# Two-layer block with pooling, top-k attention and memory branches in split fp32

A Trainium2 kernel in Tile, and a series of changes to it. Each change is traced through the code, then its result is given.

Each of two layers normalises x, projects it with fp32 operands split into rounded high and low F32R parts, and sums three matmuls per product in PSUM. The layer then runs a memory-attention branch, a windowed-pooling branch and a top-128 block-masked attention branch, gates and merges them, and adds the result to x. Most intermediates are 2 KiB tiles of the single tag `s2`, whose slot count is `N_S2`. Most weights pass through the tags `wraw`, `whi` and `wlo`, and matmul results through the PSUM tags `pj`, `at`, `tr` and `pv`. Waits follow the tiles that each instruction reads and writes, with `issue_after` adding chosen orderings, and a slot returns only when every access to its tile is done.

## The inputs

The reference program's inputs, by name, type and shape:

~~~text
x: float32 [1, 512, 1024]
mem: float32 [1, 256, 1024]
norm_g: float32 [2, 1024]
w_in: float32 [2, 1024, 7752]
pool_w: float32 [2, 4, 128, 128]
pool_scale: float32 [2, 512]
mem_norm_g: float32 [2, 1024]
w_mem_kv: float32 [2, 1024, 1024]
w_branch: float32 [2, 3, 512, 1024]
w_out: float32 [2, 1024, 1024]
rel_bias: float32 [32, 8]
final_g: float32 [1024]
~~~

## The kernel

This version passes the check below.

~~~python
from contextlib import ExitStack
import numpy as np
import concourse.bass as bass
import concourse.tile as tile
from concourse import mybir
from concourse.masks import make_identity
from concourse._compat import with_exitstack
F32 = mybir.dt.float32
F32R = mybir.dt.float32r
AF = mybir.ActivationFunctionType
ALU = mybir.AluOpType
AX = mybir.AxisListType
PSUM = bass.MemoryType.PSUM
DRAM = bass.MemoryType.DRAM
P = 128
D = 1024
S = 512
M = 256
DEPTH = 2
KT = D // P
H = 8
DH = 64
MH = 4
TOPK = 128
NQ = S // P
EPS = 1e-6
NEG = -1e30
TAKEN = -3e38
ATTN_SCALE = 64 ** -0.5
IDX_W_SCALE = (64 ** -0.5) * (8 ** -0.5)
MEM_SCALE = 128 ** -0.5
NREL = 640
C_PU, C_PZ, C_AQ, C_AK, C_AV, C_AZ = 0, 512, 1024, 1536, 2048, 2560
C_IQ, C_IK, C_MQ, C_MZ, C_G = 3072, 3584, 3656, 4168, 4680
TILED = (("iq", C_IQ, 4), ("mq", C_MQ, 4), ("pu", C_PU, 4), ("aq", C_AQ, 4), ("ak", C_AK, 4),
         ("mz", C_MZ, 4), ("pz", C_PZ, 4), ("az", C_AZ, 4), ("g0", C_G, 8), ("g1", C_G + 1024, 8),
         ("g2", C_G + 2048, 8))
TILE_AT = {}
_n = 0
for _name, _c, _k in TILED:
    TILE_AT[_name] = _n
    _n += _k
N_TILED = _n
G_NORM, G_MEM, G_POOL, G_FINAL = 0, 8, 16, 40
@with_exitstack
def kernel_body(
    ctx: ExitStack,
    tc: tile.TileContext,
    xT: bass.AP,
    memT: bass.AP,
    small: bass.AP,
    w_tiled: bass.AP,
    w_idx: bass.AP,
    w_av: bass.AP,
    w_pool: bass.AP,
    w_mk: bass.AP,
    w_mv: bass.AP,
    w_br: bass.AP,
    w_out: bass.AP,
    rel_bias: bass.AP,
    onehot: bass.AP,
    out: bass.AP,
):
    nc = tc.nc
    V, A, G, T = nc.vector, nc.scalar, nc.gpsimd, nc.tensor
    cpool = ctx.enter_context(tc.tile_pool(name="cpool", bufs=1))
    keep = ctx.enter_context(tc.tile_pool(name="keep", bufs=1))
    wpool = ctx.enter_context(tc.tile_pool(name="wpool", bufs=3))
    work = ctx.enter_context(tc.tile_pool(name="work", bufs=2))
    dram = ctx.enter_context(tc.tile_pool(name="dram", bufs=1, space=DRAM))
    psum = ctx.enter_context(tc.tile_pool(name="psum", bufs=1, space=PSUM))
    count = [0]
    on_pe, on_pool, on_act, on_dve, on_sp = [], [], [], [], []
    def matmul(*a, **kw):
        on_pe[:] = [T.matmul(*a, **kw)]
    def behind_pe():
        return tc.issue_after(on_pe[0].ins)
    def nm(base):
        count[0] += 1
        return f"{base}_{count[0]}"
    N_S2 = 51
    SH1, PUMP1, PUMP2 = 0, 2, 9
    IQ_AT = (2, 3)
    MS = (2, 4, 5)
    def s2(base, dt=F32, shape=(P, S)):
        return work.tile(list(shape), dt, tag="s2", name=nm(base), bufs=N_S2)
    def wide(base):
        return work.tile([P, 1280], F32, tag="wide", name=nm(base), bufs=3)
    def small_tile(base, shape, dt=F32, bufs=6):
        return work.tile(list(shape), dt, tag=base, name=nm(base), bufs=bufs)
    PSUM_BUFS = {"pj": 3, "at": 2, "tr": 2, "pv": 1}
    def bank(tag, shape=(P, S)):
        return psum.tile(list(shape), F32, tag=tag, name=nm(tag), bufs=PSUM_BUFS[tag])
    def pj():
        return bank("pj")
    ident = cpool.tile([P, P], F32, tag="ident", name="ident")
    make_identity(nc, ident)
    ones = cpool.tile([P, 1], F32, tag="ones", name="ones")
    G.memset(ones, 1.0)
    mhalf = cpool.tile([P, 4], F32, tag="mhalf", name="mhalf")
    G.memset(mhalf, -0.5)
    warm = cpool.tile([P, 4], F32, tag="warm", name="warm")
    mask0 = cpool.tile([P, P], F32, tag="mask0", name="mask0")
    G.memset(mask0, 0.0)
    G.memset(mask0[0:64, 64:128], NEG)
    gains = cpool.tile([P, 48], F32, tag="gains", name="gains")
    edge = cpool.tile([P, 4, 16], F32, tag="edge", name="edge")
    for g in range(4):
        w = 2 << g
        for t in range(16):
            G.memset(edge[:, g, t:t + 1], float(np.float32(w) / np.float32(min(t + 1, w))))
    h_hi = [keep.tile([P, S], F32R, tag=f"hh{k}", name=f"hh{k}") for k in range(KT)]
    h_lo = [keep.tile([P, S], F32R, tag=f"hl{k}", name=f"hl{k}") for k in range(KT)]
    mem_row = cpool.tile([P, M], F32, tag="mem_row", name="mem_row")
    mem_col = cpool.tile([P, 4], F32, tag="mem_col", name="mem_col")
    pool_share = [0, 0]
    def sub_lo(out_lo, src, hi):
        pool_share[0] += pool_share[1]
        eng = V
        if pool_share[0] >= 4:
            pool_share[0] -= 4
            eng = G
        eng.tensor_sub(out_lo, src, hi)
    def split(hi, lo, src):
        A.copy(hi, src)
        return V.tensor_sub(lo, src, hi)
    def split_scaled(hi, lo, src, scale):
        on_act[:] = [A.mul(hi, src, scale)]
        return V.scalar_tensor_tensor(lo, src, scale, hi.bitcast(F32), op0=ALU.mult, op1=ALU.subtract)
    def chunk(src, n=1024, eng=None):
        raw = wpool.tile([P, 1024], F32, tag="wraw", name=nm("wraw"), bufs=3)
        nc.sync.dma_start(raw[:, :n], src)
        hi = wpool.tile([P, 1024], F32R, tag="whi", name=nm("whi"), bufs=4)
        lo = wpool.tile([P, 1024], F32R, tag="wlo", name=nm("wlo"), bufs=4)
        A.copy(hi[:, :n], raw[:, :n])
        if eng is None:
            sub_lo(lo[:, :n], raw[:, :n], hi[:, :n])
        else:
            eng.tensor_sub(lo[:, :n], raw[:, :n], hi[:, :n])
        return hi, lo
    def chunk_dma(src, n=1024):
        hi = wpool.tile([P, 1024], F32R, tag="whi", name=nm("whi"), bufs=4)
        lo = wpool.tile([P, 1024], F32R, tag="wlo", name=nm("wlo"), bufs=4)
        G.dma_start(hi[:, :n], src)
        A.mul(lo[:, :n], hi[:, :n].bitcast(F32), -1.0)
        G.dma_start(lo[:, :n], src, accum_op=ALU.add)
        return hi, lo
    def mm3(ps, w_hi, w_lo, r_hi, r_lo, start, stop):
        matmul(ps, w_hi, r_hi, start=start, stop=False)
        matmul(ps, w_hi, r_lo, start=False, stop=False)
        matmul(ps, w_lo, r_hi, start=False, stop=stop)
    def mm3v(ps, t_hi, t_lo, w_hi, w_lo, start, stop):
        matmul(ps, t_hi, w_hi, start=start, stop=False)
        matmul(ps, t_hi, w_lo, start=False, stop=False)
        matmul(ps, t_lo, w_hi, start=False, stop=stop)
    def project(c, r_hi, r_lo, nk=KT, off=0, m=P, c0=0, n=S, out=None):
        hi, lo = c
        ps = pj() if out is None else out
        for k in range(nk):
            a = slice(off + k * m, off + k * m + m)
            mm3(ps[:m, :n], hi[:, a], lo[:, a], r_hi[k][:, c0:c0 + n], r_lo[k][:, c0:c0 + n],
                k == 0, k == nk - 1)
        return ps
    def tiled(l, name, i, c0=0, n=S, out=None):
        return project(chunk_dma(w_tiled[l, TILE_AT[name] + i]), h_hi, h_lo, c0=c0, n=n, out=out)
    def square_sums(col, sq, nb, start, stop):
        for b in range(nb):
            matmul(col[:, b:b + 1], sq[:, b * P:(b + 1) * P], ones, start=start and b == 0, stop=stop,
                     skip_group_check=True)
    def rstd_cols(col, nb, r):
        v = small_tile("rs_v", [P, 4])
        V.tensor_scalar(v[:, :nb], col[:, :nb], 1.0 / D, EPS, op0=ALU.mult, op1=ALU.add)
        on_pool[:] = [G.tensor_tensor(r[:, :nb], v[:, :nb], mhalf[:, :nb], op=ALU.pow)]
    def spread(r, nb):
        pb = bank("at")
        for b in range(nb):
            matmul(pb[:, b * P:(b + 1) * P], r[:, b:b + 1].to_broadcast([P, P]), ident,
                     start=True, stop=True)
        return pb
    def norm_add(sums, k, xk, n=S, apart=KT - 1):
        sq = s2("sq")[:, :n]
        on_act[:] = [A.activation(sq, xk, AF.Square)]
        last = on_act[0]
        if k not in (0, apart):
            last = V.tensor_add(sums[0], sums[0], sq)
        else:
            sums.append(sq)
        return last
    def norm_cols(sums, nb=NQ):
        col = bank("tr")
        for i, sq in enumerate(sums):
            square_sums(col, sq, nb, i == 0, i == len(sums) - 1)
        r = small_tile("rs_r", [P, 4])
        rstd_cols(col, nb, r)
        return r
    def norm_x(l, x, pb):
        for k in range(KT):
            hf = s2("hf")
            g = 20 * l + G_NORM + k
            V.scalar_tensor_tensor(hf, x[k], gains[:, g:g + 1], pb, op0=ALU.mult, op1=ALU.mult)
            A.copy(h_hi[k], hf)
            V.tensor_sub(h_lo[k], hf, h_hi[k])
    def load_mem(ks=range(0, KT, 2)):
        ms = []
        for k in ks:
            t = s2("mem", shape=(P, 2, M))
            on_sp[:] = [nc.sync.dma_start(t, memT[k * P:(k + 2) * P, :].rearrange("(a p) m -> p a m", p=P))]
            ms.append(t)
        return ms
    def mem_parts(l, m, k):
        hi = s2("memh", F32R, (P, 2, M))
        lo = s2("meml", F32R, (P, 2, M))
        for a in range(2):
            g = 20 * l + G_MEM + k + a
            on_dve[:] = [split_scaled(hi[:, a, :], lo[:, a, :], m[:, a, :], gains[:, g:g + 1])]
        return [hi[:, 0, :], hi[:, 1, :]], [lo[:, 0, :], lo[:, 1, :]]
    def mem_k(l, h, mh, ml, c, banks):
        if h % 2 == 0:
            banks.append(pj())
        project(c, mh, ml, n=M, out=banks[-1][:, h % 2 * M:h % 2 * M + M])
    def mem_k_norm(banks):
        fs = []
        for ps in banks:
            fs.append(s2("mkf", shape=(P, 2, M)))
            V.tensor_mul(fs[-1], ps.rearrange("p (a m) -> p a m", a=2),
                         mem_row[:, None, :].to_broadcast([P, 2, M]))
        return fs
    def mem_k_end(fs):
        mk = []
        for f in fs:
            hi = s2("mkh", F32R, (P, 2, M))
            lo = s2("mkl", F32R, (P, 2, M))
            split(hi, lo, f)
            mk += [(hi[:, 0, :], lo[:, 0, :]), (hi[:, 1, :], lo[:, 1, :])]
        return mk
    def mem_v(l, c, b, mh, ml, part, pv):
        hi, lo = part
        for a in range(2):
            k = 2 * c + a
            w = slice(a * 512, a * 512 + 512)
            tk = slice(b * P, b * P + P)
            mm3v(pv[b], mh[k][:, tk], ml[k][:, tk], hi[:, w], lo[:, w], k == 0, k == KT - 1)
    def mem_v_end(pv):
        mv = []
        for b in range(2):
            hi = s2("mvh", F32R)
            lo = s2("mvl", F32R)
            split_scaled(hi, lo, pv[b], mem_col[:, b:b + 1])
            mv.append((hi, lo))
        return mv
    nc.scalar.dma_start(gains, small)
    A.activation(warm, mhalf, AF.Square)
    raw, hi, lo = (wpool.tile([P, 1024], t, tag=g, name=nm(g), bufs=n)
                   for t, g, n in ((F32, "wraw", 3), (F32R, "whi", 4), (F32R, "wlo", 4)))
    mem0, mh, ml = [], [], []
    for i in range(2):
        c = slice(i * 512, (i + 1) * 512)
        mem0 += load_mem((4 * i,))
        nc.sync.dma_start(raw[:, c], w_mk[0, 0, :, c])
        mem0 += load_mem((4 * i + 2,))
        for k in (4 * i, 4 * i + 2):
            a, b = mem_parts(0, mem0[k // 2], k)
            mh += a
            ml += b
            if k == 4 * i:
                A.copy(hi[:, c], raw[:, c])
                V.tensor_sub(lo[:, c], raw[:, c], hi[:, c])
    first = [(hi, lo)]
    with tc.issue_after(on_sp[0].ins), tc.issue_after(on_act[0].ins), tc.issue_after(on_dve[0].ins):
        first += [chunk(w_mk[0, 1], eng=V)]
    sq = []
    for k in range(0, KT, 2):
        sq.append(s2("sq", shape=(P, 2, M)))
        G.tensor_mul(sq[-1], mem0[k // 2], mem0[k // 2])
        if k > 0:
            G.tensor_add(sq[0], sq[0], sq[-1])
    x = [s2("x") for _ in range(KT)]
    def load_x(*ks):
        for k in ks:
            last = nc.sync.dma_start(x[k], xT[k * P:(k + 1) * P, :])
        return tc.issue_after(last.ins)
    sums = []
    with load_x(0, 1):
        first.append(chunk(w_mk[0, 2], eng=V))
        behind = load_x(2, 3, 4)
    for k in range(3):
        norm_add(sums, k, x[k])
    with behind, tc.issue_after(on_act[0].ins):
        first.append(chunk(w_mk[0, 3], eng=V))
        behind = load_x(5, 6, 7)
    for k in range(3, 7):
        last = norm_add(sums, k, x[k])
    norm_add(sums, 7, x[7])
    banks, pv = [], [pj(), bank("pv")]
    mem_k(0, 0, mh, ml, first[0], banks)
    for h in (1, 2):
        with behind_pe():
            mem_k(0, h, mh, ml, first[h], banks)
    with behind_pe():
        col = bank("tr")
        for a in range(2):
            square_sums(col, sq[0][:, a, :], 2, a == 0, a == 1)
    with behind, tc.issue_after(last.ins), tc.issue_after(on_act[0].ins):
        rstd_cols(col, 2, mem_col)
        parts_v = [chunk(w_mv[0, c], eng=V) for c in range(2)]
    with behind_pe():
        mem_k(0, 3, mh, ml, first[3], banks)
    with behind_pe():
        r = norm_cols(sums)
    with behind_pe():
        mem_v(0, 0, 0, mh, ml, parts_v[0], pv)
    with behind_pe():
        pb = spread(r, NQ)
    with behind_pe():
        V.tensor_copy(mem_row, spread(mem_col, 2)[:, :M])
    with behind_pe():
        mem_v(0, 0, 1, mh, ml, parts_v[0], pv)
    mkf = mem_k_norm(banks)
    with tc.issue_after(on_pool[0].ins):
        parts_v += [chunk(w_mv[0, c], eng=G) for c in (2, 3)]
    with behind_pe():
        for c in range(1, 4):
            for b in range(2):
                mem_v(0, c, b, mh, ml, parts_v[c], pv)
    norm_x(0, x, pb)
    mk = mem_k_end(mkf)
    mv = mem_v_end(pv)
    bias_one = dram.tile([H, NREL], F32, name="bias_one")
    bias_row = dram.tile([H, P, NREL], F32, name="bias_row")
    x1 = dram.tile([D, S], F32, name="x1")
    def bias_heads():
        oh = wide("oh")[:32, :NREL]
        br = wide("br")[:H, :NREL]
        rb = small_tile("rb", [32, H], bufs=1)
        nc.sync.dma_start(oh, onehot)
        nc.sync.dma_start(rb, rel_bias)
        for i in range(2):
            c = slice(i * 320, (i + 1) * 320)
            ps = bank("at")
            matmul(ps[:H, :320], rb, oh[:, c], start=True, stop=True)
            A.copy(br[:, c], ps[:H, :320])
        nc.sync.dma_start(bias_one, br)
    def bias_rows():
        for h in range(H):
            nc.sync.dma_start(bias_row[h], bass.AP(tensor=bias_one.tensor, offset=bias_one.offset + h * NREL,
                                                   ap=[[0, P], [1, NREL]]))
    def rel_tile(h):
        e = s2("rel")
        nc.sync.dma_start(e, bass.AP(tensor=bias_row.tensor, offset=bias_row.offset + h * P * NREL + 127,
                                     ap=[[NREL - 1, P], [1, 512]]))
        return e
    background = []
    def pump(n, behind):
        n = min(n, len(background))
        if n:
            with tc.issue_after(behind.ins):
                for _ in range(n):
                    background.pop(0)()
    for l in range(DEPTH):
        pool_share[1] = 1
        ps = project(chunk_dma(w_idx[l], 8 * 72), h_hi, h_lo, m=72)
        ik_hi = s2("ikh", F32R)
        ik_lo = s2("ikl", F32R)
        for o in (0, 64):
            A.copy(ik_hi[o:o + 64, :], ps[0:64, :])
            V.tensor_sub(ik_lo[o:o + 64, :], ps[0:64, :], ik_hi[0:64, :])
        iw_row = s2("iwr")
        A.mul(iw_row[0:8, :], ps[64:72, :], IDX_W_SCALE)
        iw = small_tile("iw", [P, 3, 8], bufs=2)
        pt = bank("tr")
        for b in range(3):
            T.transpose(pt[:, b * 8:b * 8 + 8], iw_row[0:8, (b + 1) * P:(b + 2) * P], ident[0:8, 0:8])
        V.tensor_copy(iw.rearrange("p a b -> p (a b)"), pt[:, :24])
        def stack_pair(ps, n, scale=None):
            out2 = []
            for e in range(2):
                t = s2("stk", F32R)
                a, b = slice(64 * e, 64 * e + 64), slice(64 - 64 * e, 128 - 64 * e)
                if scale is None:
                    A.copy(t[a, :n], ps[a, :n])
                    V.tensor_sub(t[b, :n], ps[a, :n], t[a, :n])
                else:
                    A.mul(t[a, :n], ps[a, :n], scale)
                    V.scalar_tensor_tensor(t[b, :n], ps[a, :n], scale, t[a, :n].bitcast(F32),
                                           op0=ALU.mult, op1=ALU.subtract)
                out2.append(t)
            return out2
        iq = []
        for i in range(4):
            iq += stack_pair(tiled(l, "iq", i, c0=P, n=S - P, out=bank("at") if i in IQ_AT else None), S - P)
        vt = []
        pv = [pj(), pj(), pj(), bank("pv")]
        def values(c, i, part):
            hi, lo = part
            b, a = divmod(i, 2)
            k = 2 * c + a
            w = slice(a * 512, a * 512 + 512)
            tk = slice(b * P, b * P + P)
            mm3v(pv[b], h_hi[k][:, tk], h_lo[k][:, tk], hi[:, w], lo[:, w], k == 0, k == KT - 1)
        score = {}
        def index_score(qb, h):
            n = (qb + 1) * P
            if h == 0:
                score[qb] = s2("acc")
            acc = score[qb][:, :n]
            ps = bank("at")
            q = iq[h][:, (qb - 1) * P:qb * P]
            matmul(ps[:, :n], q, ik_hi[:, :n], start=True, stop=False)
            matmul(ps[:, :n], q, ik_lo[:, :n], start=False, stop=True)
            r = s2("relu")
            A.activation(r[:, :n], ps[:, :n], AF.Relu)
            w = iw[:, qb - 1, h:h + 1]
            if h == 0:
                V.tensor_scalar(acc, r[:, :n], w, None, op0=ALU.mult)
            else:
                V.scalar_tensor_tensor(acc, r[:, :n], w, acc, op0=ALU.mult, op1=ALU.add)
            if h == 7:
                G.memset(acc[0:64, n - 64:n], NEG)
        part = chunk_dma(w_av[l, 0])
        for i in range(8):
            values(0, i, part)
        if l == 0:
            bias_heads()
        for qb in range(1, NQ):
            part = chunk_dma(w_av[l, qb])
            for h in range(8):
                index_score(qb, h)
                values(qb, h, part)
        for b in range(NQ):
            t2 = []
            for g in range(2):
                t = s2("v", F32R, (P, 4, P))
                src = pv[b][:, g * 256:(g + 1) * 256].rearrange("p (h d) -> p h d", d=DH)
                A.copy(t[:, :, 0:64], src)
                V.tensor_sub(t[:, :, 64:128], src, t[:, :, 0:64])
                t2.append(t)
            vt.append(t2)
        def topk_round(qb, r):
            n = (qb + 1) * P
            a = score[qb]
            m8 = small_tile("m8", [P, 8])
            V.max(m8, a[:, :n])
            V.match_replace(out=a[:, :n], in_to_replace=m8, in_values=a[:, :n], imm_value=TAKEN)
        def mask_of(qb):
            n = (qb + 1) * P
            a = score[qb]
            V.tensor_scalar(a[:, :n], a[:, :n], TAKEN, NEG, op0=ALU.not_equal, op1=ALU.mult)
            G.memset(a[0:64, n - 64:n], NEG)
        for r in range(TOPK // 8):
            for qb in (1, 2, 3):
                background.append(lambda qb=qb, r=r: topk_round(qb, r))
        for qb in (1, 2, 3):
            background.append(lambda qb=qb: mask_of(qb))
        def to_keys(col_of, kb, qbs, col0, hi, lo):
            pt = bank("tr")
            for i, qb in enumerate(qbs):
                T.transpose(pt[:, i * P:(i + 1) * P], col_of(qb, kb), ident)
            n = len(qbs) * P
            A.copy(hi[:, col0:col0 + n], pt[:, :n])
            V.tensor_sub(lo[:, col0:col0 + n], pt[:, :n], hi[:, col0:col0 + n])
        def parts(base):
            return (work.tile([P, 1408], F32R, tag="pth", name=nm(base + "h"), bufs=2),
                    work.tile([P, 1408], F32R, tag="ptl", name=nm(base + "l"), bufs=2))
        y, yh, yl = {}, {}, {}
        mqs, pms, mps = {}, {}, {}
        def mq_tile(h):
            hi = s2("mqh", F32R)
            lo = s2("mql", F32R)
            mqs[h] = hi, lo
            return split(hi, lo, tiled(l, "mq", h, out=bank("at") if h == 0 else None))
        def mem_soft(h):
            mq_hi, mq_lo = mqs.pop(h)
            st = small_tile("mst", [P, 4, 4], bufs=4)
            pms[h] = []
            for g in range(2):
                ps = bank("at")
                for a in range(2):
                    tk = slice((2 * g + a) * P, (2 * g + a + 1) * P)
                    o = ps[:, a * M:(a + 1) * M]
                    matmul(o, mq_hi[:, tk], mk[h][0], start=True, stop=False)
                    matmul(o, mq_hi[:, tk], mk[h][1], start=False, stop=False)
                    matmul(o, mq_lo[:, tk], mk[h][0], start=False, stop=True)
                V.tensor_reduce(st[:, 0, 2 * g:2 * g + 2], ps.rearrange("p (a m) -> p a m", a=2),
                                op=ALU.max, axis=AX.X)
                V.tensor_scalar(st[:, 1, 2 * g:2 * g + 2], st[:, 0, 2 * g:2 * g + 2], -MEM_SCALE, None,
                                op0=ALU.mult)
                pp = s2("pm")
                for a in range(2):
                    i = 2 * g + a
                    A.activation(pp[:, a * M:(a + 1) * M], ps[:, a * M:(a + 1) * M], AF.Exp,
                                 bias=st[:, 1, i:i + 1], scale=MEM_SCALE, accum_out=st[:, 2, i:i + 1])
                V.reciprocal(st[:, 3, 2 * g:2 * g + 2], st[:, 2, 2 * g:2 * g + 2])
                for a in range(2):
                    i = 2 * g + a
                    V.tensor_scalar(pp[:, a * M:(a + 1) * M], pp[:, a * M:(a + 1) * M],
                                    st[:, 3, i:i + 1], None, op0=ALU.mult)
                    pms[h].append(pp[:, a * M:(a + 1) * M])
        def mem_turn(h):
            pm = pms.pop(h)
            hi, lo = parts("pm")
            for mb in range(2):
                to_keys(lambda qb, kb: pm[qb][:, kb * P:(kb + 1) * P], mb, range(NQ), mb * S, hi, lo)
            mps[h] = hi, lo
        def mem_mix(h):
            hi, lo = mps.pop(h)
            ps = bank("pv")
            for mb in range(2):
                w = slice(h * P, h * P + P)
                c = slice(mb * S, mb * S + S)
                mm3(ps, mv[mb][0][:, w], mv[mb][1][:, w], hi[:, c], lo[:, c], mb == 0, mb == 1)
            t = s2("ym")
            A.copy(t, ps)
            y["m", h] = t
        pw = s2("pw", shape=(P, 4, P))
        nc.sync.dma_start(pw, w_pool[l].rearrange("p (g d) -> p g d", g=4))
        pw_hi = s2("pwh", F32R, (P, 4, P))
        pw_lo = s2("pwl", F32R, (P, 4, P))
        A.copy(pw_hi, pw)
        G.tensor_sub(pw_lo, pw, pw_hi)
        pools, pls = {}, {}
        def pool_tile(g):
            ps = tiled(l, "pu", g)
            u = wide("pu")
            G.memset(u[:, 0:16], 0.0)
            A.copy(u[:, 16:16 + S], ps)
            uw = s2("uw")
            A.mul(uw, ps, float(2 << g))
            cur = u
            step = 1
            for i in range(g + 1):
                nxt = wide("ps")
                if i < g:
                    G.memset(nxt[:, 0:16], 0.0)
                G.tensor_add(nxt[:, 16:16 + S], cur[:, 16:16 + S], cur[:, 16 - step:16 + S - step])
                cur = nxt
                step *= 2
            G.tensor_mul(cur[:, 16:32], cur[:, 16:32], edge[:, g, :])
            d = s2("pd")
            G.tensor_sub(d, cur[:, 16:16 + S], uw)
            pools[g] = d
        def pool_split(g):
            hi = s2("plh", F32R)
            lo = s2("pll", F32R)
            pls[g] = hi, lo
            split_scaled(hi, lo, pools.pop(g), 1.0 / (2 << g))
        def pool_mix(g):
            hi, lo = pls.pop(g)
            ps = bank("pv")
            mm3(ps, pw_hi[:, g, :], pw_lo[:, g, :], hi, lo, True, True)
            t = s2("yp")
            A.mul(t, ps, gains[:, 20 * l + G_POOL + g:20 * l + G_POOL + g + 1])
            y["p", g] = t
        def z_tile(b, i):
            ps = tiled(l, b + "z", i)
            t = s2("z")
            A.activation(t, ps, AF.Tanh, scale=0.5)
            V.scalar_tensor_tensor(t, t, 1.0, ps, op0=ALU.add, op1=ALU.mult)
            V.tensor_mul(t, t, y.pop((b, i)))
            yh[b, i] = s2("yh", F32R)
            yl[b, i] = s2("yl", F32R)
            return split_scaled(yh[b, i], yl[b, i], t, 0.5)
        acc, gate = {}, {}
        mg_hi, mg_lo = {}, {}
        def gate_tile(bi, j):
            ps = tiled(l, f"g{bi}", j)
            s = s2("sg")
            A.activation(s, ps, AF.Tanh, scale=0.5)
            gate[bi, j] = s
        def branch_tile(bi, jp):
            b = "pam"[bi]
            c = chunk(w_br[l, bi, jp])
            for a in range(2):
                j = 2 * jp + a
                s = gate.pop((bi, j))
                ps = project(c, [yh[b, i] for i in range(4)], [yl[b, i] for i in range(4)], nk=4, off=a * 512)
                last = V.scalar_tensor_tensor(s, s, 1.0, ps, op0=ALU.add, op1=ALU.mult)
                if j not in acc:
                    acc[j] = s
                else:
                    G.tensor_add(acc[j], acc[j], s)
            return last
        def merge(j):
            mg_hi[j] = s2("mgh", F32R)
            mg_lo[j] = s2("mgl", F32R)
            split_scaled(mg_hi[j], mg_lo[j], acc[j], 0.5)
        def branch_units(bi):
            out = []
            for jp in range(4):
                out += [lambda j=2 * jp + a: gate_tile(bi, j) for a in range(2)]
                out.append(lambda jp=jp: branch_tile(bi, jp))
            return out
        qs, khs, kls = {}, {}, {}
        def q_pair(i):
            qs[2 * i], qs[2 * i + 1] = stack_pair(tiled(l, "aq", i), S, ATTN_SCALE)
        def k_pair(i):
            ps = tiled(l, "ak", i)
            for e in range(2):
                kh = s2("kh", F32R)
                kl = s2("kl", F32R)
                a, b = slice(64 * e, 64 * e + 64), slice(64 - 64 * e, 128 - 64 * e)
                A.copy(kh[a, :], ps[a, :])
                A.copy(kh[b, :], ps[a, :])
                V.tensor_sub(kl[a, :], ps[a, :], kh[a, :])
                V.tensor_sub(kl[b, :], ps[a, :], kh[a, :])
                khs[2 * i + e], kls[2 * i + e] = kh, kl
        probs, pts = {}, {}
        Q_COL = (0, 128, 384, 768)
        def bias_of(h):
            rel = rel_tile(h)
            p = wide("p")
            for qb in range(NQ):
                n = (qb + 1) * P
                mb = mask0 if qb == 0 else score[qb]
                G.tensor_add(p[:, Q_COL[qb]:Q_COL[qb] + n], rel[:, 512 - n:512], mb[:, :n])
            probs[h] = p
        def soft(h, qbs):
            p = probs[h]
            st = small_tile("ast", [P, 3, 4], bufs=6)
            for qb in qbs:
                n = (qb + 1) * P
                nn = max(n, 256)
                ps = bank("at")
                q = qs[h][:, qb * P:(qb + 1) * P]
                matmul(ps[:, :nn], q, khs[h][:, :nn], start=True, stop=False)
                matmul(ps[:, :nn], q, kls[h][:, :nn], start=False, stop=True)
                pq = p[:, Q_COL[qb]:Q_COL[qb] + n]
                V.tensor_tensor_reduce(out=pq, in0=ps[:, :n], in1=pq, op0=ALU.add, op1=ALU.min,
                                       scale=-1.0, scalar=3e38, accum_out=st[:, 0, qb:qb + 1])
                A.activation(pq, pq, AF.Exp, bias=st[:, 0, qb:qb + 1], scale=-1.0,
                             accum_out=st[:, 1, qb:qb + 1])
                V.reciprocal(st[:, 2, qb:qb + 1], st[:, 1, qb:qb + 1])
                V.tensor_scalar(pq, pq, st[:, 2, qb:qb + 1], None, op0=ALU.mult)
        KEY_COL = (0, 512, 896, 1152)
        def turn(h, kbs):
            p = probs[h]
            if h not in pts:
                pts[h] = parts("pt")
                for t in pts[h]:
                    G.memset(t[:, 1152:1280].bitcast(F32), 0.0)
            hi, lo = pts[h]
            def col_of(qb, kb):
                c = Q_COL[qb] + kb * P
                return p[:, c:c + P]
            for kb in kbs:
                to_keys(col_of, kb, range(kb, NQ), (0, 512, 896, 1280)[kb], hi, lo)
        def mix(h):
            hi, lo = pts.pop(h)
            ps = bank("pv")
            e = h % 2
            for kb in range(NQ):
                q0 = min(kb, 2) * P
                w = vt[kb][h // 4][:, h % 4, :]
                for part in (hi, lo):
                    matmul(ps[:, q0:S], w, part[:, KEY_COL[kb]:KEY_COL[kb] + S - q0],
                             start=kb == 0 and part is hi, stop=kb == NQ - 1 and part is lo)
            if e == 0:
                y["a", h // 2] = s2("ya")
            t = s2("yt")
            a, b = slice(64 * e, 64 * e + 64), slice(64 - 64 * e, 128 - 64 * e)
            A.copy(t[a, :], ps[b, :])
            V.tensor_add(y["a", h // 2][a, :], ps[a, :], t[a, :])
        pool_share[1] = SH1
        units, after = [], {}
        for i in range(4):
            units += [lambda i=i: mq_tile(i), lambda i=i: pool_tile(3 - i)]
            for n, f in ((MS[0], lambda i=i: mem_soft(i)), (MS[1], lambda i=i: mem_turn(i)), (MS[2], lambda i=i: mem_mix(i)),
                         (4, lambda i=i: pool_split(3 - i)), (6, lambda i=i: pool_mix(3 - i))):
                after.setdefault(2 * i + n, []).append(f)
        units += [lambda b=b, i=i: z_tile(b, 3 - i if b == "p" else i) for b in "mp" for i in range(4)]
        for n, u in enumerate(units):
            for f in after.get(n, ()):
                f()
            last = u()
            if last:
                pump(PUMP1, last)
        if l == 0:
            bias_rows()
        for f in branch_units(0):
            last = f()
            if last:
                pump(PUMP2, last)
        q_pair(0)
        k_pair(0)
        while background:
            background.pop(0)()
        bias_of(0)
        pool_share[1] = 0
        fill = branch_units(2)
        def filler(i, pair):
            if i % 2 == 0 and i < 6:
                pair(i // 2 + 1)
            elif fill:
                fill.pop(0)()
        for i in range(H + 1):
            if i < H:
                soft(i, (0, 1))
                if i + 1 < H:
                    bias_of(i + 1)
            filler(i, q_pair)
            if i < H:
                soft(i, (2, 3))
            if i > 1:
                mix(i - 2)
            if i > 0:
                turn(i - 1, (0, 1))
            filler(i, k_pair)
            if i > 0:
                turn(i - 1, (2, 3))
        filler(H + 1, None)
        mix(H - 1)
        while fill:
            fill.pop(0)()
        for i in range(4):
            z_tile("a", i)
        if l + 1 < DEPTH:
            mh, ml = [], []
            for i, m in enumerate(load_mem()):
                a, b = mem_parts(l + 1, m, 2 * i)
                mh += a
                ml += b
        for jp in range(4):
            for a in range(2):
                gate_tile(1, 2 * jp + a)
            branch_tile(1, jp)
            for a in range(2):
                merge(2 * jp + a)
        x = []
        sums, first = [], []
        src = xT if l == 0 else x1
        for j in range(KT):
            x.append(s2("x"))
            nc.sync.dma_start(x[j], src[j * P:(j + 1) * P, :])
        mg = [mg_hi[k] for k in range(KT)], [mg_lo[k] for k in range(KT)]
        if l + 1 < DEPTH:
            for j in range(KT):
                ps = project(chunk(w_out[l, j]), *mg)
                V.tensor_add(x[j], x[j], ps)
                nc.scalar.dma_start(x1[j * P:(j + 1) * P, :], x[j])
                norm_add(sums, j, x[j], apart=None)
            banks = []
            mem_k(l + 1, 0, mh, ml, chunk(w_mk[l + 1, 0], eng=G), banks)
            c1, c2 = (chunk(w_mk[l + 1, h], eng=G) for h in (1, 2))
            with behind_pe():
                r = norm_cols(sums)
            with behind_pe():
                mem_k(l + 1, 1, mh, ml, c1, banks)
            with behind_pe():
                pb = spread(r, NQ)
            norm_x(l + 1, x, pb)
            mem_k(l + 1, 2, mh, ml, c2, banks)
            mem_k(l + 1, 3, mh, ml, chunk(w_mk[l + 1, 3], eng=G), banks)
            mk = mem_k_end(mem_k_norm(banks))
            pv = [pj(), bank("pv")]
            for c in range(4):
                part = chunk(w_mv[l + 1, c], eng=G)
                for b in range(2):
                    mem_v(l + 1, c, b, mh, ml, part, pv)
            mv = mem_v_end(pv)
    sums = {0: [], 1: []}
    def last_tile(j, c, halves):
        c0, n = halves[0] * 256, len(halves) * 256
        ps = project(c, *mg, c0=c0, n=n)
        xj = x[j][:, c0:c0 + n]
        V.tensor_add(xj, xj, ps[:, :n])
        for i in halves:
            norm_add(sums[i], counts[i], x[j][:, i * 256:i * 256 + 256], 256)
            counts[i] += 1
        A.mul(xj, xj, gains[:, G_FINAL + j:G_FINAL + j + 1])
    def finish(half, r):
        c = slice(half * 256, half * 256 + 256)
        pb = spread(r, 2)
        if half == 0:
            pbs = s2("pbs")
            A.copy(pbs[:, :256], pb[:, :256])
        for k in (0, 2, 6, 4):
            o = s2("o", shape=(P, 2, 256))
            for a in range(2):
                if k == 6 and half == 0:
                    G.tensor_mul(o[:, a, :], x[k + a][:, c], pbs[:, :256])
                else:
                    V.tensor_mul(o[:, a, :], x[k + a][:, c], pb[:, :256])
            nc.sync.dma_start(out[k * P:(k + 2) * P, c].rearrange("(a p) t -> p a t", p=P), o)
    counts = [0, 0]
    for j in range(KT - 3):
        last_tile(j, chunk(w_out[l, j]), (0, 1))
    tail = [(j, chunk(w_out[l, j])) for j in range(KT - 3, KT)]
    for j, c in tail:
        last_tile(j, c, (0,))
    last_tile(*tail[2], (1,))
    r = norm_cols(sums[0], 2)
    last_tile(*tail[1], (1,))
    finish(0, r)
    last_tile(*tail[0], (1,))
    finish(1, norm_cols(sums[1], 2))
def _bucket_onehot():
    rel = np.arange(NREL) - 511
    n = np.abs(rel)
    large = 8 + (np.log(np.maximum(n, 1).astype(np.float32) / np.float32(8)) / np.float32(np.log(128.0))
                 * np.float32(8)).astype(np.int32)
    b = np.where(rel > 0, 16, 0) + np.where(n < 8, n, np.minimum(large, 15))
    return (np.arange(32)[:, None] == b[None, :]).astype(np.float32)
def kernel(x, mem, norm_g, w_in, pool_w, pool_scale, mem_norm_g, w_mem_kv, w_branch, w_out, rel_bias,
           final_g):
    import concourse.bacc as bacc
    from concourse.bass_utils import run_bass_kernel_spmd
    def arr(a):
        return np.ascontiguousarray(np.asarray(a))
    x, mem, norm_g, w_in, pool_w, pool_scale, mem_norm_g, w_mem_kv, w_branch, w_out, rel_bias, final_g = (
        np.asarray(a) for a in (x, mem, norm_g, w_in, pool_w, pool_scale, mem_norm_g, w_mem_kv, w_branch,
                                w_out, rel_bias, final_g))
    L = DEPTH
    def cols(w, c, n, k):
        t = w[:, :, c:c + n * P].reshape(L, k, P, n, P).transpose(0, 3, 2, 1, 4)
        return t.reshape(L, n, P, k * P)
    def rows(w):
        return w.reshape(L, 4, 2, P, 512).transpose(0, 1, 3, 2, 4).reshape(L, 4, P, 1024)
    def per_part(g):
        return g.reshape(-1, P).T
    arrays = {
        "xT": arr(x[0].T),
        "memT": arr(mem[0].T),
        "small": arr(np.concatenate(
            [per_part(g) for l in range(L) for g in (norm_g[l], mem_norm_g[l], pool_scale[l])]
            + [per_part(final_g)], axis=1)),
        "w_tiled": arr(np.concatenate([cols(w_in, c, n, KT) for _, c, n in TILED], axis=1)),
        "w_idx": arr(w_in[:, :, C_IK:C_IK + 72].reshape(L, KT, P, 72).transpose(0, 2, 1, 3).reshape(L, P, KT * 72)),
        "w_av": arr(rows(w_in[:, :, C_AV:C_AV + 512])),
        "w_pool": arr(pool_w.transpose(0, 2, 1, 3).reshape(L, P, 512)),
        "w_mk": arr(cols(w_mem_kv, 0, 4, KT)),
        "w_mv": arr(rows(w_mem_kv[:, :, 512:])),
        "w_br": arr(w_branch.reshape(L, 3, 4, P, 4, 2, P).transpose(0, 1, 4, 3, 5, 2, 6).reshape(L, 3, 4, P, 1024)),
        "w_out": arr(cols(w_out, 0, 8, KT)),
        "rel_bias": arr(rel_bias),
        "onehot": _bucket_onehot(),
    }
    nc = bacc.Bacc("TRN2", target_bir_lowering=False, num_devices=1, dynamic_dma_scratch_size=1024)
    args = [nc.dram_tensor(f"in_{n}", a.shape, mybir.dt.from_np(a.dtype), kind="ExternalInput").ap()
            for n, a in arrays.items()]
    out = nc.dram_tensor("out_T", (D, S), F32, kind="ExternalOutput").ap()
    with tile.TileContext(nc) as tc:
        kernel_body(tc, *args, out)
    r = run_bass_kernel_spmd(nc, [{f"in_{n}": a for n, a in arrays.items()}], core_ids=[0])
    return np.ascontiguousarray(r.results[0]["out_T"].T)[None]
~~~

## The check

Each version is built for the chip and then run in the instruction-level simulator with its race detector on. The run must end, and the outputs must be finite and agree with the reference within bounds. A version can fail by a data race (a PSUM bank conflict among them), a semaphore race, a deadlock, NaN or inf, wrong values, a read of memory that it has not written, or a refusal by the build. The simulator fills memory that was never written with NaN and refuses most reads of bytes that still belong to an earlier tile. Tile gives a tile its slot at its first write; tiles of one tag take their slots in the order in which the code first writes them, while other ready work may be reordered; a deadlock over slots is found when the kernel is built.

## Change 1, to the kernel above

~~~diff
--- before.py
+++ after.py
@@ -78,7 +78,7 @@
     def nm(base):
         count[0] += 1
         return f"{base}_{count[0]}"
-    N_S2 = 51
+    N_S2 = 36
     SH1, PUMP1, PUMP2 = 0, 2, 9
     IQ_AT = (2, 3)
     MS = (2, 4, 5)
@@ -130,20 +130,13 @@
     def chunk(src, n=1024, eng=None):
         raw = wpool.tile([P, 1024], F32, tag="wraw", name=nm("wraw"), bufs=3)
         nc.sync.dma_start(raw[:, :n], src)
-        hi = wpool.tile([P, 1024], F32R, tag="whi", name=nm("whi"), bufs=4)
-        lo = wpool.tile([P, 1024], F32R, tag="wlo", name=nm("wlo"), bufs=4)
+        hi = wpool.tile([P, 1024], F32R, tag="whi", name=nm("whi"), bufs=3)
+        lo = wpool.tile([P, 1024], F32R, tag="wlo", name=nm("wlo"), bufs=3)
         A.copy(hi[:, :n], raw[:, :n])
         if eng is None:
             sub_lo(lo[:, :n], raw[:, :n], hi[:, :n])
         else:
             eng.tensor_sub(lo[:, :n], raw[:, :n], hi[:, :n])
-        return hi, lo
-    def chunk_dma(src, n=1024):
-        hi = wpool.tile([P, 1024], F32R, tag="whi", name=nm("whi"), bufs=4)
-        lo = wpool.tile([P, 1024], F32R, tag="wlo", name=nm("wlo"), bufs=4)
-        G.dma_start(hi[:, :n], src)
-        A.mul(lo[:, :n], hi[:, :n].bitcast(F32), -1.0)
-        G.dma_start(lo[:, :n], src, accum_op=ALU.add)
         return hi, lo
     def mm3(ps, w_hi, w_lo, r_hi, r_lo, start, stop):
         matmul(ps, w_hi, r_hi, start=start, stop=False)
@@ -162,7 +155,7 @@
                 k == 0, k == nk - 1)
         return ps
     def tiled(l, name, i, c0=0, n=S, out=None):
-        return project(chunk_dma(w_tiled[l, TILE_AT[name] + i]), h_hi, h_lo, c0=c0, n=n, out=out)
+        return project(chunk(w_tiled[l, TILE_AT[name] + i]), h_hi, h_lo, c0=c0, n=n, out=out)
     def square_sums(col, sq, nb, start, stop):
         for b in range(nb):
             matmul(col[:, b:b + 1], sq[:, b * P:(b + 1) * P], ones, start=start and b == 0, stop=stop,
@@ -250,8 +243,8 @@
         return mv
     nc.scalar.dma_start(gains, small)
     A.activation(warm, mhalf, AF.Square)
-    raw, hi, lo = (wpool.tile([P, 1024], t, tag=g, name=nm(g), bufs=n)
-                   for t, g, n in ((F32, "wraw", 3), (F32R, "whi", 4), (F32R, "wlo", 4)))
+    raw, hi, lo = (wpool.tile([P, 1024], t, tag=g, name=nm(g), bufs=3)
+                   for t, g in ((F32, "wraw"), (F32R, "whi"), (F32R, "wlo")))
     mem0, mh, ml = [], [], []
     for i in range(2):
         c = slice(i * 512, (i + 1) * 512)
@@ -358,7 +351,7 @@
                     background.pop(0)()
     for l in range(DEPTH):
         pool_share[1] = 1
-        ps = project(chunk_dma(w_idx[l], 8 * 72), h_hi, h_lo, m=72)
+        ps = project(chunk(w_idx[l], 8 * 72, eng=G), h_hi, h_lo, m=72)
         ik_hi = s2("ikh", F32R)
         ik_lo = s2("ikl", F32R)
         for o in (0, 64):
@@ -416,13 +409,13 @@
                 V.scalar_tensor_tensor(acc, r[:, :n], w, acc, op0=ALU.mult, op1=ALU.add)
             if h == 7:
                 G.memset(acc[0:64, n - 64:n], NEG)
-        part = chunk_dma(w_av[l, 0])
+        part = chunk(w_av[l, 0])
         for i in range(8):
             values(0, i, part)
         if l == 0:
             bias_heads()
         for qb in range(1, NQ):
-            part = chunk_dma(w_av[l, qb])
+            part = chunk(w_av[l, qb])
             for h in range(8):
                 index_score(qb, h)
                 values(qb, h, part)
~~~

The change removes `chunk_dma`, sends its callers through `chunk`, lowers `N_S2` from 51 to 36, and gives `whi` and `wlo` three buffers each. Two things are to be checked: whether 36 `s2` slots cover the tiles live together through `branch_units(0)` and the attention loop, and whether three `whi` and `wlo` slots serve the four chunks in `first`, all written ahead of `mem_k` in the code.

Ahead of `branch_units(0)` 27 `s2` tiles are live: 3 in `score`, 8 in `vt`, 16 in `yh` and `yl`. Its eight `sg` tiles become `acc` and make 35. Its last projections then free the 8 tiles of branch p, so 27 stay through attention. Each head pair adds 2 tiles in `q_pair` and 4 in `k_pair`. Where code order passes 36, later readers release slots and take none: `soft` reads a written head, and `branch_tile` folds a written `s` into `acc[j]`. No request is tighter than `rel` for head 6. Heads 4 and 5 are through `soft`, the pending `sg` is folded, and 27 + 6 + 2 `ya` + 1 is 36.

`first` takes four chunks, so the fourth `whi` finds three slots held. The first `mem_k` call stands outside `behind_pe()`; `mh`, `ml` and `first[0]` are written and a `pj` bank is open. Its 24 matmuls run and return one pair. Afterwards `parts_v` puts two chunks beside `first[3]`, and `tail` holds three.

Verdict: it passes the check.

Result: the version passed the check.

## Change 2, on top of change 1

~~~diff
--- before.py
+++ after.py
@@ -78,7 +78,7 @@
     def nm(base):
         count[0] += 1
         return f"{base}_{count[0]}"
-    N_S2 = 36
+    N_S2 = 56
     SH1, PUMP1, PUMP2 = 0, 2, 9
     IQ_AT = (2, 3)
     MS = (2, 4, 5)
@@ -137,6 +137,13 @@
             sub_lo(lo[:, :n], raw[:, :n], hi[:, :n])
         else:
             eng.tensor_sub(lo[:, :n], raw[:, :n], hi[:, :n])
+        return hi, lo
+    def chunk_dma(src, n=1024):
+        hi = wpool.tile([P, 1024], F32R, tag="whi", name=nm("whi"), bufs=4)
+        lo = wpool.tile([P, 1024], F32R, tag="wlo", name=nm("wlo"), bufs=4)
+        G.dma_start(hi[:, :n], src)
+        A.mul(lo[:, :n], hi[:, :n].bitcast(F32), -1.0)
+        G.dma_start(lo[:, :n], src, accum_op=ALU.add)
         return hi, lo
     def mm3(ps, w_hi, w_lo, r_hi, r_lo, start, stop):
         matmul(ps, w_hi, r_hi, start=start, stop=False)
~~~

The change raises `N_S2` from 36 to 56 and defines `chunk_dma`, which requests `whi` and `wlo` with `bufs=4`, beside `chunk`, which requests them with `bufs=3`. Two things are to be checked: whether 56 `s2` slots fit in an SBUF partition together with every other pool, and whether the tags `whi` and `wlo` receive only one buffer count from the code that executes.

`s2` takes 56 × 2 = 112 KiB per partition, `wide` 3 × 5 = 15, `pth` and `ptl` 4 × 5.5 = 22, and the small tiles of `work` 1.41. `wpool` holds nine tiles of 4 KiB, 36 in all, `keep` 32 and `cpool` 2.56, which sums to 220.97 KiB. The Trainium skill ("SBUF — State Buffer") gives 224 KiB of active memory per partition, and `dynamic_dma_scratch_size=1024` sets 1 KiB of that aside, so the pools fit. Code order never has more than 40 `s2` tiles live, so 56 slots serve each request.

In the version it starts from, `tiled` calls `chunk(w_tiled[l, TILE_AT[name] + i])`, the index projection calls `chunk(w_idx[l], 8 * 72, eng=G)`, and both `part` lines call `chunk` on `w_av`. The prologue's generator passes `bufs=3`, and so does `chunk`. Defining `chunk_dma` binds a name; its two `wpool.tile` requests with `bufs=4` are evaluated on a call. Tags `whi` and `wlo` therefore receive three from every request that executes.

Verdict: it passes the check.

Result: the version passed the check.

## Change 3, to the kernel above

~~~diff
--- before.py
+++ after.py
@@ -78,7 +78,8 @@
     def nm(base):
         count[0] += 1
         return f"{base}_{count[0]}"
-    N_S2 = 51
+    N_S2 = 46
+    N_D = 4
     SH1, PUMP1, PUMP2 = 0, 2, 9
     IQ_AT = (2, 3)
     MS = (2, 4, 5)
~~~

The change lowers `N_S2` from 51 to 46 and adds a constant `N_D` set to 4. Two things are to be checked: whether 46 `s2` slots let every request proceed while `yh`, `yl`, `vt`, `score` and `acc` are live in `branch_units(0)`, and whether `N_D` leaves every tile, loop and other name in `kernel_body` as it was.

Ahead of `branch_units(0)` 27 `s2` tiles are live: 3 in `score`, 8 in `vt`, 16 in `yh` and `yl`. Its eight `sg` tiles, which become `acc`, raise that to 35, and its last projections drop branch p to leave 27. Code order peaks in the attention loop, at `rel` for head 4: 27, two `sg` of branch m, 3 tiles of head 3, 6 of heads 4 and 5, one `ya` and `rel`, which is 40. The tag is first written in code order, so the earliest waiting instruction meets at most 39 held slots of 46 and can run. Every request proceeds.

`N_D = 4` binds a local integer between `N_S2` and `SH1, PUMP1, PUMP2 = 0, 2, 9`. Tile counts come from `N_S2`, `PSUM_BUFS` and literal `bufs`; loops count by literals and by names such as `NQ`, `KT`, `H` and `DEPTH`, and no loop bound changes. The new name makes no tile and emits no instruction. `work` itself shrinks by 10 KiB.

Verdict: it passes the check.

Result: the version passed the check.

## Change 4, on top of change 1

~~~diff
--- before.py
+++ after.py
@@ -78,7 +78,7 @@
     def nm(base):
         count[0] += 1
         return f"{base}_{count[0]}"
-    N_S2 = 36
+    N_S2 = 56
     SH1, PUMP1, PUMP2 = 0, 2, 9
     IQ_AT = (2, 3)
     MS = (2, 4, 5)
~~~

The change raises `N_S2`, the buffer count of the `s2` tag, from 36 to 56. Two things are to be checked: whether 56 `s2` slots of 2 KiB fit in an SBUF partition beside `keep`, `wide`, `pth`, `ptl` and the three-buffer `wraw`, `whi` and `wlo`, and whether each `s2` slot is reused only after the last reader of its earlier tile.

`s2` takes 56 × 2 = 112 KiB per partition, `wide` 15, `pth` and `ptl` 22, and the small tiles 1.41. `wraw`, `whi` and `wlo` have three 4 KiB buffers each, 36 together; `keep` adds 32 and `cpool` 2.56. The sum is 220.97 KiB. The Trainium skill ("SBUF — State Buffer") states 224 KiB of active memory per partition, and `dynamic_dma_scratch_size=1024` takes 1 KiB for descriptors, so about 223 remain and the pools fit.

Each call of `s2` makes a new tile of the tag, and a slot passes on only when every access to its earlier tile has finished. In `bias_of`, a DMA writes `rel` and four `G.tensor_add` instructions read it; the next owner's first write waits for all four. The same rule makes the slot of `x[j]` wait for the `nc.scalar.dma_start` that stores it to `x1`. In code order at most 40 tiles are live: 27 lasting ones, 2 `sg`, 9 of `q_pair` and `k_pair`, one `ya` and `rel`. With 56 slots no request stalls for good.

Verdict: it passes the check.

Result: the version passed the check.

## Change 5, on top of change 2

~~~diff
--- before.py
+++ after.py
@@ -78,7 +78,7 @@
     def nm(base):
         count[0] += 1
         return f"{base}_{count[0]}"
-    N_S2 = 56
+    N_S2 = 36
     SH1, PUMP1, PUMP2 = 0, 2, 9
     IQ_AT = (2, 3)
     MS = (2, 4, 5)
~~~

The change lowers `N_S2` from 56 to 36 and leaves both `chunk` and the definition of `chunk_dma` in place. Two things are to be checked: whether 36 `s2` slots cover `yh`, `yl`, `vt`, `score`, `acc` and the `q_pair` and `k_pair` tiles wherever they are live together, and whether `whi` and `wlo` are requested with a single buffer count by the code that executes.

Through attention 27 `s2` tiles last: 3 in `score`, 8 in `vt`, 8 `yh` and `yl` of branch m, 8 in `acc`. Before it, `branch_units(0)` reaches 27 + 8 = 35. At `k_pair` for heads 4 and 5 code order holds 27, two `sg`, 3 tiles of head 3, 2 from `q_pair` and one `ya`: 35, with 4 to come. `soft` for head 3 reads only written tiles and returns 3; `branch_tile` returns both `sg`, leaving 30 + 4 = 34. At heads 6 and 7 the same point holds 27 + 1 + 3 + 2 + 2; `soft` for head 5 returns 3, giving 32 + 4 = 36. The next `rel` waits until the first half of `branch_tile` folds the one `sg`, for which a `pj` bank is open: 35 + 1 = 36. The next `sg` and then `yt` of head 3 take that last slot in turn, the second half of `branch_tile` folding the `sg` between them. All are served.

`tiled`, the `w_idx` projection and both `part` lines call `chunk`, which passes `bufs=3`, as does the prologue's generator. The `bufs=4` requests lie in the body of `chunk_dma`, which executes on a call. Both tags see one count, three.

Verdict: it passes the check.

Result: the version passed the check.

## Change 6, to the kernel above

~~~diff
--- before.py
+++ after.py
@@ -78,7 +78,7 @@
     def nm(base):
         count[0] += 1
         return f"{base}_{count[0]}"
-    N_S2 = 51
+    N_S2 = 28
     SH1, PUMP1, PUMP2 = 0, 2, 9
     IQ_AT = (2, 3)
     MS = (2, 4, 5)
~~~

The change lowers `N_S2`, the buffer count of the `s2` tag, from 51 to 28. Two things are to be checked: whether 28 slots let `gate_tile` obtain its tiles in `branch_units(0)` while `yh`, `yl`, `vt`, `score` and `acc` are live, and whether they cover `x`, `mg_hi`, `mg_lo`, `mh` and `ml` where the first layer passes into the second.

Ahead of `branch_units(0)` 27 `s2` tiles are live: 3 in `score`, 8 in `vt`, 16 in `yh` and `yl`. The first `gate_tile` takes slot 28 as `sg`. The second waits for a slot with its `pj` bank full. The first `branch_tile` finishes `a` = 0, but its `a` = 1 bank waits for that second `sg`. The third `gate_tile` fills the last of three `pj` banks and queues behind in tag order, so the fourth gets no bank and the later `branch_tile` calls cannot project.

Those projections are the remaining readers of branch p's 8 tiles. Branch m waits for `branch_units(2)`, `score` and `vt` for `bias_of` and `mix`, which need later `s2` tiles. Slot waits on projection, projection on bank, bank on slot: a deadlock.

At the layer change `mg_hi`, `mg_lo`, `mh` and `ml` hold 24 and `x` asks for 8, 32 against 28. Projections 4 to 6 would fill `pj` waiting for `x`, a second fault, met later in the code.

Verdict: it deadlocks.

Result: the version deadlocked.

~~~text
DeadlockException: Deadlock detected!
Tile pth_555_3034 (needed by I-3036, InstMemset from kernel.py::639) is waiting for a slot of tag 'pth' of pool 'work' (bufs=2); all of that tag's slots are held by pth_501_2737, pth_527_2881.
Tile ptl_556_3035 (needed by I-3037, InstMemset from kernel.py::639) is waiting for a slot of tag 'ptl' of pool 'work' (bufs=2); all of that tag's slots are held by ptl_502_2738, ptl_528_2882.
[cut]
~~~

## Change 7, to the kernel above

~~~diff
--- before.py
+++ after.py
@@ -78,7 +78,7 @@
     def nm(base):
         count[0] += 1
         return f"{base}_{count[0]}"
-    N_S2 = 51
+    N_S2 = 56
     SH1, PUMP1, PUMP2 = 0, 2, 9
     IQ_AT = (2, 3)
     MS = (2, 4, 5)
~~~

The change raises `N_S2`, the buffer count of the `s2` tag, from 51 to 56. Two things are to be checked: whether 56 `s2` slots of 2 KiB fit in an SBUF partition beside `keep`, `wide`, `wraw`, `pth`, `ptl` and the four-buffer `whi` and `wlo`, and whether each `s2` slot is reused only after the last reader of its earlier tile.

`s2` now takes 56 × 2 = 112 KiB per partition. `wide` adds 3 × 5 = 15, and `pth` and `ptl`, two tiles of 5.5 each, add 22, so these tags bring `work` to 149 KiB. `keep` holds sixteen tiles of 2 KiB, 32 in all. In `wpool`, `wraw` has three tiles of 4 KiB and `whi` and `wlo` four each: eleven tiles, 44 KiB. The sum is 149 + 32 + 44 = 225 KiB, before `cpool`, the small tiles of `work` and the 1024 bytes named in `dynamic_dma_scratch_size=1024`. The Trainium skill ("SBUF — State Buffer") gives a partition 224 KiB of active memory. The pools do not fit, and `work`, opened after `cpool`, `keep` and `wpool`, is the pool left without room.

Slot reuse is sound in itself: a slot passes on when every access to its earlier tile is done, and code order has at most 40 `s2` tiles live. That ordering needs addresses for the pool, which the build cannot give, so it refuses the kernel.

Verdict: the build refuses it.

Result: the version was refused by the build.

~~~text
ValueError: Not enough space for pool "work" with 150.40625 kb per partition, max_allocated=0 in MemoryType.SB. There was 144.28125 kb per partition left
  Pool allocated at kernel.py:69
  line 841, in kernel: kernel_body(tc, *args, out)
~~~

## Change 8, to the kernel above

~~~diff
--- before.py
+++ after.py
@@ -78,7 +78,7 @@
     def nm(base):
         count[0] += 1
         return f"{base}_{count[0]}"
-    N_S2 = 51
+    N_S2 = 34
     SH1, PUMP1, PUMP2 = 0, 2, 9
     IQ_AT = (2, 3)
     MS = (2, 4, 5)
~~~

The change lowers `N_S2`, the buffer count of the `s2` tag, from 51 to 34. Two things are to be checked: whether the last `gate_tile` of `branch_units(0)` can obtain a slot while `yh`, `yl`, `vt`, `score` and `acc` are live, and whether `k_pair` and `rel_tile` can obtain theirs in the attention loop from readers that do not wait on them.

Ahead of `branch_units(0)` 27 `s2` tiles are live: 3 in `score`, 8 in `vt`, 16 in `yh` and `yl`. Seven `sg` make 34 when the last `gate_tile` asks. The last `branch_tile` projects without a slot: its two `pj` banks and the gate's are three. Branch p's 8 tiles return and this place holds.

In the loop 27 remain. Even with head 3 through `soft` and both `sg` of branch m folded, `rel` for head 4 finds heads 4 and 5 holding 2 + 4 and `ya` one: 34 of 34. `score` stays for that very `bias_of`. `soft` for head 4 fills both `at` banks and waits for its `p`, so six q and k tiles stay. `mix` for head 1 keeps the one `pv` bank until `yt`, behind `rel` in tag order, so `vt` and `ya` stay. A `gate_tile`, the last `q_pair` and the last `k_pair` hold three `pj` banks, waiting for tiles behind `rel`; `branch_tile` cannot project, so branch m and `acc` stay. Every holder waits on `rel`: a deadlock.

Verdict: it deadlocks.

Result: the version deadlocked.

~~~text
DeadlockException: Deadlock detected!
Tile pth_608_3327 (needed by I-3329, InstMemset from kernel.py::639) is waiting for a slot of tag 'pth' of pool 'work' (bufs=2); all of that tag's slots are held by pth_555_3034, pth_581_3178.
Tile ptl_609_3328 (needed by I-3330, InstMemset from kernel.py::639) is waiting for a slot of tag 'ptl' of pool 'work' (bufs=2); all of that tag's slots are held by ptl_556_3035, ptl_582_3179.
[cut]
~~~
